# A change to a kernel

A Trainium2 kernel in raw Bass. Each change is traced through the code before it is run; then its result is given, and at the end why.

## The inputs

From the reference program:

~~~python
D_MODEL = 2048
BATCH = 1
SEQ = 128
DEPTH = 1
DEC_BATCH = 1
DEC_SEQ = 256
PAST_LEN = 128
GRID_W = 64
EPS = 1e-6
F32 = jnp.float32
SSD_HEADS = 16
SSD_HEADDIM = 64
SSD_INNER = SSD_HEADS * SSD_HEADDIM
SSD_GROUPS = 4
D_STATE = 64
CONV_W = 5
CHUNK = 128
XBC_DIM = SSD_INNER + 2 * SSD_GROUPS * D_STATE
N_HEADS = 16
KV_HEADS = 4
HEAD_DIM = 64
ATTN_INNER = N_HEADS * HEAD_DIM
KV_INNER = KV_HEADS * HEAD_DIM
Q_BLOCK = 128
ROPE_THETA = 10000.0
POOL_GROUPS = 4
POOL_INNER = 1024
POOL_GROUP_DIM = POOL_INNER // POOL_GROUPS
POOL_WINDOWS = (2, 4, 8, 16)
N_BRANCHES = 3
N_EXPERTS = 16
N_EXPERT_GROUPS = 4
EXPERTS_PER_GROUP = N_EXPERTS // N_EXPERT_GROUPS
TOP_K = 2
D_FF = 512
IN_SPLITS = (SSD_INNER, XBC_DIM, SSD_HEADS, SSD_HEADS, ATTN_INNER, KV_INNER, KV_INNER, POOL_INNER)
D_IN = SSD_INNER + XBC_DIM + 2 * SSD_HEADS + ATTN_INNER + 2 * KV_INNER + POOL_INNER + N_BRANCHES * D_MODEL
kernel_name = 'hybrid_dit_prefix_step'
~~~

The reference program's inputs, by name, type and shape:

~~~text
x_prompt: float32 [1, 128, 2048]
x_sample: float32 [1, 256, 2048]
cache_k: float32 [1, 1, 128, 4, 64]
cache_v: float32 [1, 1, 128, 4, 64]
state_ssd_fwd: float32 [1, 1, 16, 64, 64]
state_ssd_bwd: float32 [1, 1, 16, 64, 64]
c: float32 [1, 2048]
c_ctx: float32 [2048]
w_ada: float32 [1, 2048, 12288]
b_ada: float32 [1, 12288]
norm_mix: float32 [1, 2048]
norm_ffn: float32 [1, 2048]
w_in: float32 [1, 2048, 11296]
conv_w: float32 [1, 5, 1536]
conv_b: float32 [1, 1536]
a_log: float32 [1, 2, 16]
dt_bias: float32 [1, 2, 16]
d_skip: float32 [1, 16]
ssd_norm: float32 [1, 1024]
q_norm: float32 [1, 64]
k_norm: float32 [1, 64]
pool_w: float32 [1, 4, 256, 256]
pool_scale: float32 [1, 1024]
w_ssd_out: float32 [1, 1024, 2048]
w_attn_out: float32 [1, 1024, 2048]
w_pool_out: float32 [1, 1024, 2048]
w_out: float32 [1, 2048, 2048]
w_router: float32 [2048, 16]
b_router: float32 [16]
w_gate_ff: float32 [1, 16, 2048, 512]
w_up_ff: float32 [1, 16, 2048, 512]
w_down_ff: float32 [1, 16, 512, 2048]
norm_final: float32 [2048]
~~~

## The kernel

This version passes the check below. Parts that the changes do not touch are left out, as marked.

~~~python
import contextlib
import concourse.bass as bass
from concourse import mybir
from concourse.bass import ds
import numpy as np
F32 = mybir.dt.float32
F32R = mybir.dt.float32r
I32 = mybir.dt.int32
ACT = mybir.ActivationFunctionType
ALU = mybir.AluOpType
AX = mybir.AxisListType.X
P = 128
D = 2048
KB = D // P
T_CTX, T_LAT, T_PAST = 128, 256, 128
T = T_CTX + T_LAT
SEG = ((0, T_CTX), (T_CTX, T))
EPS = 1e-6
GRID_W = 64
HEADS, KV, HD = 16, 4, 64
SSD_H, SSD_G = 16, 4
NCH = T // P
# ... lines 23 to 31 left out
ADA_START = [0, 4, 1, 5, 2, 6, 3, 7]
# ... lines 33 to 51 left out
    for _ in range(3):
# ... lines 53 to 55 left out
class Net:
    def __init__(self, nc, io):
# ... lines 58 to 61 left out
        self.ident = sb("ident", [P, P], F32)
        self.ones = sb("ones", [P, P], F32)
        self.mods = sb("mods", [P, 96, 2], F32)
# ... lines 65 to 78 left out
        self.bank = [nc.alloc_psum_tensor(f"bank{i}", [P, 512], F32) for i in range(8)]
# ... lines 80 to 109 left out
    def steps(self, dve):
        self.dve_steps.eng = dve
        return self.dve_steps
# ... lines 113 to 129 left out
    def split_high(self, act, k):
# ... lines 131 to 134 left out
        self.nc.scalar.activation(self.whi[:, k % W, :], self.raw[:, n % R, :], ACT.Copy).then_inc(self.hi_done, 1)
# ... lines 136 to 144 left out
    def pe_tile(self, pe, i, body, t, out, xhi, xlo, k0, blocks, between=None):
# ... lines 146 to 148 left out
        for kk in range(8):
            k, c = k0 + kk, slice(kk * P, kk * P + P)
            if kk == 4 and between is not None:
                next(between, None)
# ... lines 153 to 158 left out
def among(own, pattern):
    n = {"own": 0, "ada": 0}
    order = []
    for c in pattern:
        kind = "ada" if c == "a" else "own"
        order.append((kind, n[kind]))
        n[kind] += 1
    assert n == {"own": own, "ada": ADA_BODY}
# ... lines 167 to 173 stand in the diff
        k, c = 2 * a + kk, slice(kk * 512, kk * 512 + 512)
        j = slice(32 * (k % 4), 32 * (k % 4) + 32)
        last = N.nc.tensor.matmul(bank[j, :], N.cst[:, k, :], N.raw[:, n % R, c], start=(k < 4), stop=(k >= KB - 4))
    last.then_inc(N.ada_used, 1)
def cond_fold(N, pe, p):
    s_row, s_fold, s_add = N.ada_sems
    pe.wait_ge(s_row, p + 1)
# ... lines 181 to 193 stand in the diff
    N.wait_landed(pe, n)
    if a == 0:
        pe.wait_ge(N.ada_sems[0], i + N.ada0)
    cond_blocks(N, n, a, N.bank[7])
def ada_row(N, act, i):
    act.wait_ge(N.ada_used, (i + N.ada0 + 1) * ADA_BODY)
    N.nc.scalar.activation(N.ada_rows[:, :], N.bank[7][:, :], ACT.Copy).then_inc(N.ada_sems[0], 1)
def ada_fold(N, pe, i):
    cond_fold(N, pe, i + N.ada0)
# ... lines 203 to 208 stand in the diff
        return iter(())
    def dve(self, dve, st):
        return iter(())
    def pe(self, pe):
        return iter(())
    def pool(self, pool):
        pass
def hold(slots):
    for _ in range(slots):
        yield
class Scan(Side):
    STEPS = 30
    def __init__(self, N):
        self.N = N
        S, keep, sem = N.S, N.keep, N.sem
# ... lines 224 to 227 left out
        after, N.at = N.at, S["xs_at"]
        S["hi"] = self.ohi = keep("ssd_out_hi", [P, 8, T], F32R)
        S["lo"] = self.olo = keep("ssd_out_lo", [P, 8, T], F32R)
        N.at = max(N.at, after)
# ... lines 232 to 234 left out
        S["kf"] = keep("k_all", [P, 2, 512], F32)
# ... lines 236 to 243 left out
        N.at = csb_at
        self.dv, self.du, self.ds, self.dq, self.dp, self.dr, self.dsp = [
            keep("dt_" + n, [32, T], F32) for n in ("v", "u", "s", "q", "p", "r", "sp")]
        N.at = S["ptl_at"] = csb_at
        S["v"] = keep("v_heads", [P, 2, T], F32)
        N.at = N.merged_at
# ... lines 250 to 257 left out
        (self.s_ld, self.s_v, self.s_abs, self.s_exp, self.s_dtr, self.s_tp, self.s_dttok, self.s_aexp, self.s_atok, self.s_cs,
# ... lines 259 to 267 left out
        self.steps = [(g, d) for g in range(SSD_G) for d in range(2)]
# ... lines 269 to 271 left out
    def rows(self, g):
        return slice(64 * (g % 2), 64 * (g % 2) + 64)
    def sp(self, sp):
# ... lines 275 to 288 left out
        for n, (g, d) in enumerate(self.steps):
# ... lines 290 to 302 left out
    def pe(self, pe):
        N, B, nc = self.N, self.N.bank, self.N.nc
# ... lines 305 to 307 left out
        for c in range(NCH):
            last = nc.tensor.transpose(B[7][:, c * 32:c * 32 + 32], self.dsp[:, c * P:(c + 1) * P], N.ident[0:32, 0:32])
# ... lines 310 to 325 left out
        for f in range(2):
            for i in range((4, 2)[f]):
                c, b = (2 * f + i // 2), 8 + i % 2
                last = nc.tensor.transpose(B[5 + f][:, i * P:i * P + P], xs[:, b, c * P:(c + 1) * P], N.ident[:, :])
            last.then_inc(self.s_x2t, 1)
        def turn(n):
            g, d = self.steps[n]
# ... lines 333 to 335 left out
            for c in range(NCH):
                for i in range(2):
                    out = B[7][:, c * 256 + i * P:c * 256 + i * P + P] if c < 2 else B[4][:, 256 + i * P:256 + i * P + P]
                    last = nc.tensor.transpose(out, xs[:, 2 * g + i, c * P:(c + 1) * P], N.ident[:, :])
# ... lines 340 to 349 left out
        for n, (g, d) in enumerate(self.steps):
# ... lines 351 to 359 left out
            if n + 1 < len(self.steps):
# ... lines 361 to 386 left out
    def act(self, act):
        N, B, A = self.N, self.N.bank, self.N.nc.scalar.activation
# ... lines 389 to 393 left out
        A(du[:, :], du[:, :], ACT.Exp, scale=-1.0).then_inc(self.s_exp, 1)
        act.wait_ge(self.s_ld, 80)
        A(self.aexp[:, :], self.aexp[:, :], ACT.Exp).then_inc(self.s_aexp, 1)
        yield from hold(5)
        act.wait_ge(self.s_tp, 1)
        A(self.dttok[:, :, :], B[7][:, 0:96], ACT.Copy).then_inc(self.s_dttok, 1)
        yield from hold(3)
        act.wait_ge(self.s_cs, 3)
        A(cstok[:, :, :], B[7][:, 128:224], ACT.Copy).then_inc(self.s_cstok, 1)
        A(N.rs_t[0:32, :], B[5][0:32, 0:T], ACT.Copy).then_inc(self.s_rows, 1)
        A(N.rs_v[0:32, :], B[6][0:32, 0:T], ACT.Copy).then_inc(self.s_rows, 1)
        yield from hold(self.STEPS - 15)
        act.wait_ge(self.s_x2t, 2)
        A(self.btok[:, 0:2, :], B[5][:, :], ACT.Copy).then_inc(self.s_btok, 1)
        A(self.btok[:, 2, :], B[6][:, 0:256], ACT.Copy).then_inc(self.s_btok, 1)
        act.wait_ge(self.s_cstok, 1)
        def states(n):
            g, d = self.steps[n]
            rows = self.rows(g)
            act.wait_ge(self.s_st, n + 1)
            A(self.stout[rows, g // 2, d, :], B[3][rows, 0:256], ACT.Copy).then_inc(self.s_stout, 1)
        for n, (g, d) in enumerate(self.steps):
# ... lines 416 to 420 left out
            A(ec[rows, :, :], csb[rows, n % 2, :, T_CTX:T], ACT.Exp).then_inc(self.s_ec, 1)
            act.wait_ge(self.s_wsub, n + 1)
            A(self.wt[:, :, :], self.wt[:, :, :], ACT.Exp).then_inc(self.s_wexp, 1)
            act.wait_ge(self.s_ec, n + 1)
            for h in range(4):
                for c in range(NCH):
                    hc = 16 * d + 4 * g + h
                    A(row[:, h, c * P:(c + 1) * P], row[:, h, c * P:(c + 1) * P], ACT.Relu, bias=cstok[:, c, hc:hc + 1],
                      scale=-1.0).then_inc(self.s_d, 1)
            act.wait_ge(self.s_d, 12 * (n + 1))
            A(row, row, ACT.Exp, scale=-1.0).then_inc(self.s_dexp, 1)
# ... lines 432 to 440 left out
        for _ in range(3):
            yield
        for b in range(8):
            act.wait_ge(self.s_norm, b + 1)
            A(self.ohi[:, b, :], z[:, b, :], ACT.Copy, scale=0.5).then_inc(self.s_ohi, 1)
            if b == 3:
                yield
    def dve(self, dve, st):
        N, B, V = self.N, self.N.bank, self.N.nc.vector
# ... lines 450 to 456 left out
        dve.wait_ge(self.s_exp, 1)
        st.chain(V.tensor_scalar(dr[:, :], du[:, :], 2.0, None, ALU.add))
        st.chain(V.reciprocal(dr[:, :], dr[:, :]))
# ... lines 460 to 468 left out
        st.chain(V.scalar_tensor_tensor(out=dp[:, :], in0=dp[:, :], scalar=1.0, in1=ds_[:, :], op0=ALU.add, op1=ALU.mult))
        dve.wait_ge(self.s_v, 1)
        st.chain(V.tensor_scalar(dv[:, :], dv[:, :], 0.0, None, ALU.max))
        V.scalar_tensor_tensor(out=dsp[:, :], in0=dp[:, :], scalar=2.0, in1=dv[:, :], op0=ALU.mult, op1=ALU.add)\
# ... lines 473 to 476 left out
        V.scalar_tensor_tensor(out=cstok[:, :, :], in0=dttok[:, :, :], scalar=-1.0,
                               in1=self.aexp[:, :].unsqueeze(1).to_broadcast([P, NCH, 32]), op0=ALU.mult, op1=ALU.mult)\
# ... lines 479 to 489 left out
        for n, (g, d) in enumerate(self.steps):
            ec, xd, xdd, s1 = self.parts(n)
            rows, gg = self.rows(g), g // 2
            hs = slice(16 * d + 4 * g, 16 * d + 4 * g + 4)
            row = csb[:, n % 2]
            ends = row[:, :, 127:T:P] if d == 0 else row[:, :, 0:T:P]
            pick = slice(0, 2) if d == 0 else slice(0, 3, 2)
# ... lines 497 to 505 left out
            V.tensor_tensor(xd[:, 0:2, :].rearrange("p c (h q) -> p c h q", h=4),
                            B[7][:, :].rearrange("p (c h q) -> p c h q", c=2, h=4),
                            dttok[:, 0:2, hs].unsqueeze(3).to_broadcast([P, 2, 4, HD]), ALU.mult).then_inc(self.s_xd, 1)
            V.tensor_tensor(xd[:, 2, :].rearrange("p (h q) -> p h q", h=4), B[4][:, 256:512].rearrange("p (h q) -> p h q", h=4),
                            dttok[:, 2, hs].unsqueeze(2).to_broadcast([P, 4, HD]), ALU.mult).then_inc(self.s_xd, 1)
# ... lines 511 to 519 left out
            V.tensor_tensor(xdd[:, :, :].rearrange("p c (h q) -> p c h q", h=4),
                            xd[:, pick, :].rearrange("p c (h q) -> p c h q", h=4),
                            self.wt[:, :, :].rearrange("p h c -> p c h").unsqueeze(3).to_broadcast([P, 2, 4, HD]),
                            ALU.mult).then_inc(self.s_xdd, 1)
            dve.wait_ge(self.s_ec, n + 1)
            st.chain(V.tensor_tensor(s1[rows, :].rearrange("p (h q) -> p h q", h=4),
                                     h0[rows, gg, d, :].rearrange("p (h q) -> p h q", h=4),
                                     ec[rows, :, self.END[d]:self.END[d] + 1].to_broadcast([64, 4, HD]), ALU.mult))
# ... lines 528 to 533 left out
            V.tensor_tensor(ec[rows, :, :], ec[rows, :, :],
                            xs[rows, 10 + gg, T_CTX:T].unsqueeze(1).to_broadcast([64, 4, T_LAT]), ALU.mult).then_inc(self.s_cd, 1)
# ... lines 536 to 541 left out
        for _ in range(3):
# ... lines 543 to 559 left out
def mix_phase(N):
# ... lines 561 to 564 left out
    rows = N.ada_rows = N.keep_top("ada_rows", [P, 512], F32)
    N.cond_sum = N.keep_top("cond_sum", [P, 2], F32)
    xt = N.xt = N.merged
    N.at = N.arena
    S = N.S = {}
# ... lines 570 to 577 left out
    N.at = S["xs_at"] - 4 * (PADW - 4) * 4
    acc = N.keep("conv_sums", [P, 2, PADW - 4], F32)
    th = N.keep("conv_tanh", [P, 2, PADW - 4], F32)
    N.at = S["q_at"]
    wdh = N.keep("w_dt_hi", [P, KB, P], F32R)
    wdl = N.keep("w_dt_lo", [P, KB, P], F32R)
    N.at = S["btok_at"]
# ... lines 585 to 591 left out
    z, q, kf, v = S["z"], S["q"], S["kf"], S["v"]
# ... lines 593 to 597 left out
    s_t, s_mhi, s_mlo = [sem("mix" + n) for n in ("_t", "_hi", "_lo")]
# ... lines 599 to 601 left out
    N.ada_sems, N.ada0 = (s_row, s_fold, s_add), chunks
    scan.s_fin = s_fin
    N.evac, N.blk0 = sem("block_evacuated"), blocks
    N.gate_read, N.out_read, N.m0 = sem("gate_bank_read"), sem("out_bank_read"), 0
    B = N.bank
    with nc.Block() as block:
        @block.sync
        def _(sp):
# ... lines 610 to 612 left out
            sp.dma_start(N.ident[:, :], io.ident).then_inc(consts_in, 16)
# ... lines 614 to 625 left out
            beside = scan.sp(sp)
            for n in range(tiles + R, tiles + 2 * blocks + R):
                N.load(sp, n)
                next(beside, None)
            for _ in beside:
                pass
# ... lines 632 to 640 left out
        def _(act):
# ... lines 642 to 645 left out
            A(ctanh[:, :, :], cond[:, :, :], ACT.Tanh, scale=0.5).then_inc(s_tanh, 1)
            def row_copy(p):
                act.wait_ge(N.ada_used, body * (p + 1))
                A(rows[:, :], B[p % 2][:, :], ACT.Copy).then_inc(s_row, 1)
            def mix_high(k):
                act.wait_ge(s_t, 2 * k + 2)
                for g, (a, b) in enumerate(SEG):
                    A(N.hhi[:, k, a:b], tmp[:, k % 4, a:b], ACT.Identity, bias=N.mods[:, k, g:g + 1], scale=1.0)\
# ... lines 654 to 674 left out
            beside = scan.act(act)
            def evacuate(b):
                act.wait_ge(N.used, 2 * b + 2)
                out = B[b % 2][:, 0:T]
                if b < zb:
                    act.wait_ge(s_conv, b + 1)
                    A(pad[:, b % 2, 2:2 + T_CTX], out[:, 0:T_CTX], ACT.Copy)
                    A(pad[:, b % 2, 6 + T_CTX:6 + T], out[:, T_CTX:T], ACT.Copy).then_inc(N.evac, 1)
                elif b < zb + 8:
# ... lines 684 to 686 left out
                    A(q[:, 6 + j % 2, :], out, ACT.Tanh, scale=0.5).then_inc(s_zt, 1)
                    A(z[:, j, :], out, ACT.Copy).then_inc(N.evac, 1)
                else:
# ... lines 690 to 694 left out
                    A(q[:, j, :] if j < 8 else kf[:, j - 8, 0:T] if j < 10 else v[:, j - 10, :], out, ACT.Copy).then_inc(N.evac, 1)
            for s in range(2 * blocks):
                N.act_hi(act, 0, 0, tiles + s)
                if s == 0:
                    A(wdh[:, :, 0:32], wdt[:, :, :], ACT.Copy).then_inc(s_dhi, 1)
                if s % 2 == 0 and s:
                    evacuate(s // 2 - 1)
                if s % 2 == 1 and 5 <= s < 2 * zb + 5:
                    b = (s - 5) // 2
                    act.wait_ge(s_conv, b + 3)
                    A(th[:, b % 2, :], acc[:, b % 2, :], ACT.Tanh, scale=0.5).then_inc(s_xtanh, 1)
                next(beside, None)
            evacuate(blocks - 1)
            for _ in beside:
                pass
        @block.vector
        def _(dve):
# ... lines 712 to 715 left out
            st = N.steps(dve)
# ... lines 717 to 722 left out
            V.reduce_sum(N.cond_sum[:, :], N.ident[:, :].rearrange("p (j c) -> p c j", j=4)[:, 0:2, :], AX).then_inc(s_sumsel, 1)
            def add(p):
                ch = ADA_START[p]
                m = N.mods[:, 4 * ch:4 * ch + 4, :]
                cond_bias(N, dve, p, ch)
                if p % 2 == 1:
                    k = slice(4 * (p // 2), 4 * (p // 2) + 4)
# ... lines 730 to 739 left out
            def mix_low(k):
                dve.wait_ge(s_mhi, 2 * k + 2)
                for g, (a, b) in enumerate(SEG):
                    V.scalar_tensor_tensor(out=N.hlo[:, k, a:b], in0=tmp[:, k % 4, a:b], scalar=N.mods[:, k, g:g + 1],
# ... lines 744 to 763 left out
            beside = scan.dve(dve, st)
            for s in range(2 * blocks):
# ... lines 766 to 796 left out
                next(beside, None)
            for _ in beside:
                pass
        @block.tensor
        def _(pe):
# ... lines 802 to 822 left out
            beside = scan.pe(pe)
            for s in range(2 * blocks):
# ... lines 825 to 838 left out
                next(beside, None)
            for _ in beside:
                pass
# ... lines 842 to 845 left out
def merge_phase(N, ohi, olo, first, name, side=None, lead=0):
# ... lines 847 to 852 left out
    side = side or Side()
    gate_bank, out_bank = N.bank[0][:, 0:T], N.bank[1][:, 0:T]
    with nc.Block() as block:
        @block.sync
        def _(sp):
            beside = side.sp(sp)
            for n in range(N.tile0 - lead, N.tile0 + iters * body):
                N.load(sp, n + R)
                next(beside, None)
            for _ in beside:
                pass
        @block.gpsimd
        def _(pool):
            side.pool(pool)
        @block.scalar
        def _(act):
            beside = side.act(act)
            for s in range(lead):
                N.act_hi(act, 0, 0, s - lead)
                if s % 2 == 1:
                    side.evacuate(act, s // 2, N.tiles_done(0, 0, s - lead))
                next(beside, None)
            for i, t, kind, o in slots:
                if kind == "ada":
                    continue
                N.act_hi(act, i, body, t)
                if o % 3 == 2:
                    m = i * 4 + o // 3
                    act.wait_ge(N.out_read, N.m0 + m + 1)
                    act.wait_ge(N.used, N.own(N.tile(i, body, t)))
# ... lines 883 to 889 stand in the diff
        @block.vector
        def _(dve):
            st = N.steps(dve)
            beside = side.dve(dve, st)
            def merge(i, t, o):
                m = i * 4 + o // 3
                dve.wait_ge(N.gate_read, N.m0 + m + 2)
# ... lines 897 to 904 left out
            for s in range(lead):
                N.dve_lo(dve, 0, 0, s - lead)
                next(beside, None)
            for i, t, kind, o in slots:
                if kind == "ada":
                    continue
                N.dve_lo(dve, i, body, t)
                if before:
                    merge(*before)
# ... lines 914 to 920 stand in the diff
            for _ in beside:
                pass
        @block.tensor
        def _(pe):
            beside = side.pe(pe)
            for s in range(lead):
                if s % 2 == 0:
                    pe.wait_ge(N.evac, N.blk0 + s // 2 + 1)
                N.pe_tile(pe, 0, 0, s - lead, N.bank[s // 2 % 2][:, 0:T], N.hhi, N.hlo, 8 * (s % 2), KB)
                next(beside, None)
            for i, t, kind, o in slots:
                if kind == "ada":
                    ada_product(N, pe, i, body, t, o)
                    continue
# ... lines 935 to 941 stand in the diff
                    pe.wait_ge(N.out_read, N.m0 + m + 1)
                    N.pe_tile(pe, i, body, t, out_bank, ohi, olo, 0, 8, between)
                else:
                    N.pe_tile(pe, i, body, t, gate_bank, N.hhi, N.hlo, 8 * (o % 3), KB, between)
                if o == 0 and i > 0:
                    ada_fold(N, pe, i - 1)
                next(beside, None)
            for _ in beside:
                pass
            ada_fold(N, pe, iters - 1)
    N.tile0 += iters * body
    N.ada0 += iters
    N.m0 += KB
    N.blk0 += lead // 2
class Attention(Side):
    def __init__(self, N):
        self.N = N
        S, keep, sem = N.S, N.keep, N.sem
        self.q, self.kf, self.v = S["q"], S["kf"], S["v"]
        N.at = S["ptl_at"]
        self.ptl = keep("probs_t_lat", [P, 2, 3, T_LAT], F32)
        end, N.at = N.at, S["ptl_at"] + 2 * T * 4
        self.sq = keep("head_squares", [P, 2, T], F32)
        N.at = max(N.at, end)
        self.vt = keep("v_tok", [P, 4, 256], F32)
# ... lines 967 to 970 left out
        end, N.at = N.at, at
        self.pr = keep("probs", [P, 4, T], F32)
        N.at = max(N.at, end)
        self.cos, self.sin = keep("rope_cos", [P, T_LAT], F32), keep("rope_sin", [P, T_LAT], F32)
        self.rot = keep("rope_swap", [P, P], F32)
        self.qkg = keep("qk_gain", [P, 2], F32)
        self.ptc = keep("probs_t_ctx", [P, 2, T_CTX], F32)
        self.mx, self.nmx, self.sm, self.rc = [keep("softmax_" + n, [P, 4], F32) for n in ("max", "bias", "sum", "rec")]
        assert N.at <= S["xs_at"]
        N.at = S["gate_at"]
        self.s_ld, self.s_sq, self.s_sqs, self.s_rs, self.s_bc, self.s_nrm, self.s_rot, self.s_rope, self.s_vT, self.s_v, \
# ... lines 982 to 988 stand in the diff
        io = self.N.io
        for dst, src in ((self.sel[:, :, :], io.head_sel), (self.selt[:, :, :], io.head_sel_t), (self.cos[:, :], io.rope[0]),
                         (self.sin[:, :], io.rope[1]), (self.rot[:, :], io.rope_swap), (self.qkg[:, :], io.qk_gain),
                         (self.kf[:, :, T:512], io.cache_k), (self.vt[:, 3, :], io.cache_v)):
            sp.dma_start(dst, src).then_inc(self.s_ld, 16)
        for _ in range(26):
            yield
        sp.wait_ge(self.s_nrm, 20)
        sp.dma_start(io.kout, self.kf[:, :, 0:T_CTX]).then_inc(self.s_out, 16)
        sp.wait_ge(self.s_v, 2)
        sp.dma_start(io.vout, self.vt[:, 0, :]).then_inc(self.s_out, 16)
        for _ in range(20):
# ... lines 1001 to 1003 left out
    def pe(self, pe):
        N, B, mm, units = self.N, self.N.bank, self.N.nc.tensor.matmul, self.units
        U = len(units)
        pe.wait_ge(self.s_ld, 128)
        for f in range(2):
            for i in range((4, 2)[f]):
                c = 2 * f + i // 2
                last = N.nc.tensor.transpose(B[2 + f][:, i * P:i * P + P], self.v[:, i % 2, c * P:(c + 1) * P], N.ident[:, :])
            last.then_inc(self.s_vT, 1)
        yield
        for b in range(10):
            pe.wait_ge(self.s_sq, b + 1)
            mm(B[4][0:32, 0:T], self.sel[:, b, :], self.sq[:, b % 2, :], start=(b == 0), stop=(b == 9)).then_inc(self.s_sqs, 1)
# ... lines 1017 to 1021 left out
        for i in range(8):
            if i < 5:
                for b in (2 * i, 2 * i + 1):
                    if b >= 2:
                        pe.wait_ge(self.s_nrm, 2 * b - 2)
                    mm(B[2 + b % 2][:, 0:T], self.selt[:, b, :], N.rstd[0:32, :], start=True, stop=True).then_inc(self.s_bc, 1)
            if 2 <= i < 7:
                for b in (2 * i - 4, 2 * i - 3):
                    pe.wait_ge(self.s_nrm, 2 * b + 2)
                    if b >= 2:
                        pe.wait_ge(self.s_rope, b - 1)
                    mm(B[4 + b % 2][:, 0:T_LAT], self.rot[:, :], self.x(b, T_CTX, T), start=True, stop=True)\
# ... lines 1034 to 1067 stand in the diff
        U = len(units)
        for b in range(10):
            if b >= 2:
                act.wait_ge(self.s_sqs, b - 1)
            A(self.sq[:, b % 2, :], self.q[:, b, :] if b < 8 else self.kf[:, b - 8, 0:T], ACT.Square).then_inc(self.s_sq, 1)
            if b == 2:
                act.wait_ge(self.s_vT, 2)
                A(self.vt[:, 0:2, :], B[2][:, :], ACT.Copy).then_inc(self.s_v, 1)
                A(self.vt[:, 2, :], B[3][:, 0:256], ACT.Copy).then_inc(self.s_v, 1)
# ... lines 1077 to 1104 stand in the diff
        U = len(units)
        for _ in range(11):
            yield
        dve.wait_ge(self.s_sqs, 10)
        st.chain(V.tensor_scalar(N.rs_v[0:32, :], B[4][0:32, 0:T], 1.0 / HD, EPS, ALU.mult, ALU.add))
        rsqrt_steps(dve, N.nc, st, N.rs_v[0:32, :], N.rstd[0:32, :], N.rs_t[0:32, :])
        V.sem_inc(self.s_rs, 1)
# ... lines 1112 to 1115 left out
        for i in range(7):
# ... lines 1117 to 1122 left out
            if i >= 2:
                for b in (2 * i - 4, 2 * i - 3):
                    x = self.x(b, T_CTX, T)
                    dve.wait_ge(self.s_rot, b + 1)
                    st.chain(V.tensor_tensor(N.rs_t[:, 0:T_LAT], B[4 + b % 2][:, 0:T_LAT], self.sin[:, :], ALU.mult))
                    st.chain(V.tensor_tensor(x, x, self.cos[:, :], ALU.mult))
                    V.tensor_tensor(x, x, N.rs_t[:, 0:T_LAT], ALU.add).then_inc(self.s_rope, 1)
                    dve.wait_ge(self.s_rope, b + 1)
            yield
        yield
# ... lines 1133 to 1154 stand in the diff
        self.N = N
        N.at = N.arena
        self.s_hi, self.s_lo = N.sem("heads_hi"), N.sem("heads_lo")
    def act(self, act):
        S = self.N.S
        for j in range(8):
            self.N.nc.scalar.activation(S["hi"][:, j, :], S["q"][:, j, :], ACT.Copy).then_inc(self.s_hi, 1)
        yield
    def dve(self, dve, st):
        S = self.N.S
# ... lines 1165 to 1172 left out
class Pooling(Side):
    SUMS, PRODUCTS, HIGH, LOW = (4, 8, 12, 16), (7, 11, 15, 18), (8, 12, 16, 19), (9, 13, 17, 19)
    STEPS = 20
    def __init__(self, N):
        self.N = N
        N.at = N.arena
        S = N.S = {}
# ... lines 1180 to 1182 left out
        self.width = 8 + T_CTX + 8 + T_LAT + 8
        self.at = (8, 8 + T_CTX + 8)
# ... lines 1185 to 1190 left out
        self.s_ld, self.s_dif, self.s_mm, self.s_hi, self.s_lo, self.s_zero = [
            N.sem("po_" + n) for n in ("loads", "diff", "mm", "hi", "lo", "zero")]
    def bank(self, i, e):
        return self.N.bank[2 + 2 * (i % 2) + e][:, 0:T]
# ... lines 1195 to 1202 left out
    def evacuate(self, act, b, done):
        N, (i, j) = self.N, divmod(b, 2)
# ... lines 1205 to 1209 left out
        for (lo, hi), o in zip(SEG, self.at):
            last = N.nc.scalar.activation(self.pad[:, i % 2, j, o:o + hi - lo], N.bank[b % 2][:, lo:hi], ACT.Copy)
        last.then_inc(N.evac, 1)
    def act(self, act):
        for u in range(self.STEPS):
            if u in self.HIGH:
# ... lines 1216 to 1219 left out
                for e in range(2):
                    act.wait_ge(self.s_mm, 2 * i + e + 1)
                    self.N.nc.scalar.activation(self.ohi[:, 2 * g + e, :], self.bank(i, e), ACT.Copy,
                                                scale=self.psc[:, 2 * g + e:2 * g + e + 1]).then_inc(self.s_hi, 1)
            yield
    def dve(self, dve, st):
        V, N = self.N.nc.vector, self.N
# ... lines 1227 to 1245 left out
        def low(i):
            for e in range(2):
                b = 2 * POOL_ORDER[i] + e
                dve.wait_ge(self.s_hi, 2 * i + e + 1)
                V.scalar_tensor_tensor(out=self.olo[:, b, :], in0=self.bank(i, e), scalar=self.psc[:, b:b + 1],
# ... lines 1251 to 1258 left out
    def pe(self, pe):
        for u in range(self.STEPS):
            if u in self.PRODUCTS:
# ... lines 1262 to 1268 left out
                for e in range(2):
                    for k in range(2):
                        last = self.N.nc.tensor.matmul(self.bank(i, e), self.pw[:, 2 * g + k, e * P:(e + 1) * P],
# ... lines 1272 to 1276 left out
def split_merged_phase(N):
    nc = N.nc
    s_hi, s_lo, x_in = N.sem("merged_hi"), N.sem("merged_lo"), N.sem("x_again")
    with nc.Block() as block:
        @block.scalar
        def _(act):
            for b in range(4):
                nc.scalar.activation(N.hhi[:, 4 * b:4 * b + 4, :], N.merged[:, 4 * b:4 * b + 4, :], ACT.Copy, scale=0.5)\
                    .then_inc(s_hi, 1)
        @block.vector
        def _(dve):
            for b in range(4):
                q = slice(4 * b, 4 * b + 4)
# ... lines 1290 to 1299 left out
def rank_steps(st, nc, v, ahead, after, before, rank):
# ... lines 1301 to 1308 left out
    st.chain(nc.vector.reduce_sum(rank, ahead, AX))
# ... lines 1310 to 1318 left out
class Experts:
    def __init__(self, N):
        sb, sem = N.keep, N.sem
        N.at, kept_top, N.top = N.arena, N.top, N.nc.sbuf_usable_end // 32 * 32
        N.gate_w = sb("half_gate_weights", [P, NCH, NE], F32)
        N.slot = sb("slot_in_group", [P, NCH, NG], F32)
        N.most = sb("most_in_group", [P, 1], I32)
        N.iota = sb("slot_numbers", [P, P], F32)
# ... lines 1327 to 1333 left out
        after, N.at = N.at, pick_at
        self.turn = sb("ident_and_w_router", [P, KB, P + NE], F32)
        assert N.at <= place_at
        N.at = place_at
# ... lines 1338 to 1351 left out
        after, N.at = N.at, at
        self.y = sb("y_normed", [P, KB, T], F32)
        self.sq = sb("y_squares", [P, 4, T], F32)
        N.at = at
# ... lines 1356 to 1361 left out
        self.before = sb("index_before", [P, 4, 4], F32)
# ... lines 1363 to 1373 left out
        N.at, N.top = after, kept_top
        names = ("picked", "place_tr", "place", "weights", "weights_sb", "steps", "gathered", "group_hi", "group_lo", "tanh",
                 "silu", "act", "act_tr", "act_hi", "act_lo", "y_hi", "y_lo", "scattered", "x_added", "gate_now", "zero",
                 "squares", "sums", "y", "y_stored")
        (self.s_pick, self.s_ptr, self.s_pl, self.s_w, self.s_ws, self.st_sem, self.s_ga, self.s_gh, self.s_gl, self.s_th,
         self.s_si, self.s_act, self.s_at, self.s_ah, self.s_al, self.s_yh, self.s_yl, self.s_sc, self.s_x,
         self.s_gc, self.s_zero, self.s_sq, self.s_sum, self.s_y, self.s_out) = [sem("ff_" + n) for n in names]
def out_phase(N, E):
    nc, io, xt, B, sem = N.nc, N.io, N.merged, N.bank, N.sem
# ... lines 1383 to 1390 left out
    s_mm, s_h, s_hh, s_hl, s_lg = [sem("out_" + n) for n in ("turned", "h", "h_hi", "h_lo", "logit_parts")]
    s_lt, s_ex, s_gb, s_cu = [sem("out_" + n) for n in ("logits", "exp", "best", "cumsum")]
    units = [(q, c) for q in range(KB // 2) for c in range(NCH)]
# ... lines 1394 to 1396 left out
    scale = N.mods[:, 4 * KB:5 * KB, :]
    shift = N.mods[:, 3 * KB:4 * KB, :]
    def seg(c):
        return 0 if c * P < T_CTX else 1
    with nc.Block() as block:
# ... lines 1402 to 1424 left out
        def _(act):
            A = nc.scalar.activation
            def of_block(m):
# ... lines 1428 to 1431 left out
                for g, (lo, hi) in enumerate(SEG):
                    A(E.u[:, m, lo:hi], xt[:, m, lo:hi], ACT.Copy, scale=N.mod_a[:, m, g:g + 1]).then_inc(s_u, 1)
            for i in range(iters):
                for t, (kind, _o) in enumerate(OUT_ORDER):
# ... lines 1436 to 1439 left out
                    if i == 0 and t == 1:
                        act.wait_ge(s_bt, 1)
                        A(E.rows[:, :], B[5][0:32, 0:P], ACT.Copy).then_inc(s_rows, 1)
                        act.wait_ge(s_mod, 1)
                    if i == 0 and t == 3:
                        A(E.turn[:, :, 0:P], N.ident[:, :].unsqueeze(1).to_broadcast([P, KB, P]), ACT.Copy).then_inc(s_turn, 1)
                    if i == 1 and t == 9:
                        act.wait_ge(s_cs, 1)
                        act.wait_ge(s_zero, 1)
                        A(E.shift[:, :, 0, P:P + NE], two(B[5][:, 0:2 * NE]), ACT.Copy).then_inc(s_cl, 1)
# ... lines 1450 to 1455 left out
            for n, (q, c) in enumerate(units):
                act.wait_ge(s_h, n + 1)
                A(N.hhi[:, 2 * q:2 * q + 2, c * P:(c + 1) * P], E.h[:, n % 4, :, 0:P], ACT.Copy).then_inc(s_hh, 1)
                A(E.lgp[:, c * NE:(c + 1) * NE, 2 * q:2 * q + 2].rearrange("p e a -> p a e"), E.h[:, n % 4, :, P:P + NE], ACT.Copy)\
                    .then_inc(s_lg, 1)
            act.wait_ge(s_lt, 1)
            A(E.ex[:, :], E.lt[:, :], ACT.Exp, scale=-1.0).then_inc(s_ex, 1)
        @block.vector
        def _(dve):
            V = nc.vector
            V.sem_inc(s_x, 4)
            st = N.steps(dve)
            V.scalar_tensor_tensor(out=N.mod_a[:, :, :], in0=scale, scalar=1.0,
# ... lines 1469 to 1477 left out
            for i in range(iters):
                for t, (kind, o) in enumerate(OUT_ORDER):
                    if kind == "own":
                        N.dve_lo(dve, i, body, t)
                    if kind == "own" and o % 2 == 1:
                        m = 4 * i + o // 2
                        dve.wait_ge(N.used, N.tiles_done(i, body, t))
                        for g, (lo, hi) in enumerate(SEG):
                            V.scalar_tensor_tensor(out=xt[:, m, lo:hi], in0=B[m % 2][:, lo:hi], scalar=N.mods[:, 2 * KB + m, g:g + 1],
# ... lines 1487 to 1491 left out
                    if i == 1 and t == 3:
# ... lines 1493 to 1497 left out
                        V.reduce_sum(E.const[:, :], E.lgp[:, 0:2 * NE, :], AX).then_inc(s_cp, 1)
# ... lines 1499 to 1507 left out
            def low(n):
                q, c = units[n]
# ... lines 1510 to 1512 left out
            for n, (q, c) in enumerate(units):
# ... lines 1514 to 1521 left out
            low(len(units) - 2)
            low(len(units) - 1)
            before, bi, sc, ex, wt, rk, sel, gs, gr, gb = E.before, E.bi, E.sc, E.ex, E.wt, E.rk, E.sel, E.gs, E.gr, E.gb
            dve.wait_ge(s_lg, len(units))
            V.reduce_sum(E.lt[:, :], E.lgp[:, :, :], AX).then_inc(s_lt, 1)
            dve.wait_ge(s_ex, 1)
            st.chain(V.tensor_scalar(ex[:, :], ex[:, :], 1.0, None, ALU.add))
            st.chain(V.reciprocal(sc[:, :], ex[:, :]))
# ... lines 1530 to 1535 left out
            st.chain(V.reduce_sum(gs[:, :, :].rearrange("p c g -> p (c g)"), rk[:, :, :], AX))
# ... lines 1537 to 1554 left out
        def _(pe):
            mm = nc.tensor.matmul
            for i in range(iters):
                for t, (kind, o) in enumerate(OUT_ORDER):
# ... lines 1559 to 1566 left out
                    if i == 0 and t == 0:
                        nc.tensor.transpose(B[5][0:32, 0:P], shift.rearrange("p k g -> p (k g)"), N.ident[:, :]).then_inc(s_bt, 1)
                    if i == 1 and t == 5:
                        pe.wait_ge(s_cp, 3)
                        pe.wait_ge(s_rows, 1)
                        mm(B[5][:, 0:2 * NE], N.ones[:, :], E.const[:, :], start=True, stop=True).then_inc(s_cs, 1)
            pe.wait_ge(s_turn, 1)
            for n, (q, c) in enumerate(units):
                bank = B[ring[q % 2][c]]
# ... lines 1576 to 1578 left out
                elif q == 1:
                    pe.wait_ge(s_cl, 1)
                    pe.wait_ge(N.ada_sems[2], N.ada0 + iters)
# ... lines 1582 to 1594 left out
            pe.wait_ge(N.ada_sems[0], N.ada0 + iters)
# ... lines 1596 to 1603 left out
    N.top = nc.sbuf_usable_end // 32 * 32
# ... lines 1605 to 1609 left out
def expert_round(N, E, r):
    nc, B, body = N.nc, N.bank, NG // 2 * len(FF_ORDER)
    A, V = nc.scalar.activation, nc.vector
# ... lines 1613 to 1618 left out
    with nc.Block() as block:
# ... lines 1620 to 1639 left out
        def _(act):
            with in_round(N, act, r):
# ... lines 1642 to 1645 left out
                def out_high(i, half, c):
                    act.wait_ge(N.used, N.tiles_done(i, body, half * GL - 1))
                    A(E.yhi[:, c * 512:(c + 1) * 512], B[2 + c][:, :], ACT.Copy).then_inc(E.s_yh, 1)
                def group(i, half):
                    for t in range(GL):
# ... lines 1651 to 1654 left out
                        for j in range(4):
                            if t == GATE_END[j] + 2:
                                act.wait_ge(N.used, N.tiles_done(i, body, half * GL + GATE_END[j]))
                                act.wait_ge(E.s_si, i * 8 + ((g0 + half) * 4 + j + 1))
                                A(E.th[:, :], B[(0, 7)[j % 2]][:, :], ACT.Tanh, scale=0.5).then_inc(E.s_th, 1)
                            if t == ACT_TR[j]:
                                act.wait_ge(E.s_at, i * 8 + ((g0 + half) * 4 + j + 1))
                                A(E.ahi[j % 2][:, :], B[6][:, :], ACT.Copy).then_inc(E.s_ah, 1)
# ... lines 1663 to 1665 left out
                for g in range(NG):
                    act.wait_ge(E.s_ptr, NG * r + g + 1)
                    A(E.place[:, g + 1, :], B[g][:, 0:T], ACT.Copy).then_inc(E.s_pl, 1)
# ... lines 1669 to 1685 left out
        def _(dve):
            with in_round(N, dve, r):
# ... lines 1688 to 1709 left out
                def add_block(n, m, bank=6):
                    if m == 0:
                        dve.wait_ge(E.s_x, n * 2 + 2)
                    dve.wait_ge(E.s_sc, n + (m + 1))
# ... lines 1714 to 1772 left out
        def _(pe):
            with in_round(N, pe, r):
# ... lines 1775 to 1782 left out
                def scatter(i, half, m, banks=(6,)):
# ... lines 1784 to 1790 left out
                    nc.tensor.matmul(o, E.ylo[:, f], rhs, start=False, stop=True).then_inc(E.s_sc, 1)
# ... lines 1792 to 1805 left out
                def group(i, half):
                    pe.wait_ge(E.s_gl, picked(i, half))
                    for t, (kind, j, u) in enumerate(FF_ORDER):
# ... lines 1809 to 1828 left out
                        if u == 0 and j > 0 and kind != "down" and i * 2 + half < NG - 1:
                            pe.wait_ge(E.s_gl, picked(i, half) + sum(at < t for _b, _t, at in PICKS))
# ... lines 1831 to 1873 left out
    N = Net(nc, io)
# ... lines 1875 to 1879 left out
    N.at = N.arena
# ... lines 1881 to 1895 left out
def lay_out(a):
# ... lines 1897 to 1905 left out
    def beside(order, own, chunk):
# ... lines 1907 to 1912 left out
        return beside(MERGE_ORDER, np.concatenate([g, o], axis=1), ADA_FIRST + 4 * i)
# ... lines 1914 to 1947 left out
        before=np.broadcast_to(np.tri(4, k=-1, dtype=f), (P, 4, 4)),
# ... lines 1949 to 1988 left out
~~~

## The check

Each version is built for the chip and then run in the instruction-level simulator with its race detector on. The run must end, and the outputs must be finite and agree with the reference within bounds. A version can fail by a data race, a semaphore race, a deadlock, NaN or inf, wrong values, a read of memory that it has not written, or a refusal by the build. The simulator fills memory that was never written with NaN and refuses most reads of bytes that still belong to an earlier tile. The race detector takes semaphore waits and drains, with what follows from them, as order. Queue order serves between TensorE's matmuls and transposes, except in the row-tile case below; on another engine it does not order a compute instruction's write after an earlier compute instruction's read, whatever the distance. It also counts as data races, when nothing orders them, two engines on one PSUM bank and 32-partition quadrant, reads included; two matmuls from different row tiles of one tiling mode into one bank and quadrant; and two Pool instructions in which different Q7 cores both read or both write the same 16 partitions, the cores being counted from each operand's start partition. A wait on an engine's compute instruction covers its earlier compute instructions. Most reads of SBUF or PSUM bytes last written under another tensor's name are refused, padding included.

## Change 1, to the kernel above

~~~diff
--- before.py
+++ after.py
@@ -167,7 +167,7 @@
     return order
 MERGE_ORDER = among(12, "ooaao" * 4)
 OUT_ORDER = among(8, "aaoo" * 4)
-SIDE_STEPS = (2, 2, 1)
+FOLD = 504
 MERGE_ADA_END = MERGE_ORDER.index(("ada", ADA_BODY - 1))
 def cond_blocks(N, n, a, bank):
     for kk in range(2):
@@ -181,13 +181,13 @@
     if p:
         pe.wait_ge(s_add, p)
     for q in range(4):
-        last = N.nc.tensor.matmul(N.bank[6][:, 2 * q:2 * q + 2], N.ada_rows[:, q * P:q * P + P], N.cond_sum[:, :], start=True,
+        last = N.nc.tensor.matmul(N.bank[6][:, FOLD + 2 * q:FOLD + 2 * q + 2], N.ada_rows[:, q * P:q * P + P], N.cond_sum[:, :], start=True,
                                   stop=True)
     last.then_inc(s_fold, 1)
 def cond_bias(N, dve, p, ch):
     _s_row, s_fold, s_add = N.ada_sems
     dve.wait_ge(s_fold, p + 1)
-    N.nc.vector.tensor_tensor(N.mods[:, 4 * ch:4 * ch + 4, :], N.bank[6][:, 0:8].rearrange("p (q g) -> p q g", g=2),
+    N.nc.vector.tensor_tensor(N.mods[:, 4 * ch:4 * ch + 4, :], N.bank[6][:, FOLD:FOLD + 8].rearrange("p (q g) -> p q g", g=2),
                               N.b_ada[:, 4 * ch:4 * ch + 4].unsqueeze(2).to_broadcast([P, 4, 2]), ALU.add).then_inc(s_add, 1)
 def ada_product(N, pe, i, body, t, a):
     n = N.tile(i, body, t)
@@ -203,6 +203,8 @@
 def ada_add(N, dve, i):
     cond_bias(N, dve, i + N.ada0, i + N.ada0)
 class Side:
+    def steps(self, tile):
+        return (2, 2, 1)[tile % 3]
     def sp(self, sp):
         return iter(())
     def act(self, act):
@@ -883,7 +885,7 @@
                     nc.scalar.activation(gt[:, :], gate_bank, ACT.Tanh, scale=0.5).then_inc(N.gate_read, 1)
                 if t == MERGE_ADA_END + 1:
                     ada_row(N, act, i)
-                for _ in range(SIDE_STEPS[o % 3]):
+                for _ in range(side.steps(12 * i + o)):
                     next(beside, None)
             for _ in beside:
                 pass
@@ -914,7 +916,7 @@
                 before = (i, t, o) if o % 3 == 2 else None
                 if o == 2 and i > 0:
                     ada_add(N, dve, i - 1)
-                for _ in range(SIDE_STEPS[o % 3]):
+                for _ in range(side.steps(12 * i + o)):
                     next(beside, None)
             merge(*before)
             ada_add(N, dve, iters - 1)
@@ -935,7 +937,7 @@
                 m = i * 4 + o // 3
                 if lead and m == 0 and o % 3 != 1:
                     pe.wait_ge(N.evac, N.blk0 + lead // 2 + (1 if o == 0 else 2))
-                between = beside if SIDE_STEPS[o % 3] == 2 else None
+                between = beside if side.steps(12 * i + o) == 2 else None
                 if o % 3 == 0:
                     pe.wait_ge(N.gate_read, N.m0 + m + 1)
                 if o % 3 == 2:
@@ -982,7 +984,9 @@
             self.s_out = [sem("at_" + n) for n in ("loads", "sq", "sqs", "rs", "bc", "nrm", "rot", "rope", "vT", "v", "out")]
         self.s_sc, self.s_mx, self.s_nmx, self.s_exp, self.s_rc, self.s_p, self.s_pt, self.s_pte, self.s_pv, self.s_o = [
             sem("at_" + n) for n in ("scores", "max", "bias", "exp", "rec", "probs", "probsT", "probsT_read", "pv", "o")]
-        self.units = [(j, a, t) for j in range(8) for a in range(2) for t in range(3)]
+        self.units = [(j, t) for j in range(8) for t in range(3)]
+    def steps(self, tile):
+        return (2, 2, 1)[tile % 3] if tile < 13 else 1
     def x(self, b, lo, hi):
         return self.q[:, b, lo:hi] if b < 8 else self.kf[:, b - 8, lo:hi]
     def sp(self, sp):
@@ -1034,34 +1038,42 @@
                         .then_inc(self.s_rot, 1)
             yield
         pe.wait_ge(self.s_rope, 10)
-        for u in range(U + 5):
+        for u in range(U + 3):
+            w = u - 2
+            if 0 <= w < U:
+                for a in range(2):
+                    pe.wait_ge(self.s_p, 2 * w + a + 1)
+                    if w >= 1:
+                        pe.wait_ge(self.s_pte, 2 * w + a - 1)
+                    for i in range(1 if units[w][1] == 0 else 3):
+                        last = N.nc.tensor.transpose(B[(4, 6)[a]][:, i * P:i * P + P], self.pr[:, 2 * (w % 2) + a, i * P:i * P + P],
+                                                     N.ident[:, :])
+                    last.then_inc(self.s_pt, 1)
             if u < U:
-                j, a, t = units[u]
-                kb, r = j // 4, slice(64 * a, 64 * a + 64)
-                if u >= 2:
-                    pe.wait_ge(self.s_exp, u - 1)
-                keys = self.kf[r, kb, 0:T_CTX] if t == 0 else self.kf[r, kb, T_CTX:512]
-                mm(B[2 + u % 2][:, 0:(T_CTX if t == 0 else T)], self.q[r, j, t * P:(t + 1) * P], keys, start=True, stop=True)\
-                    .then_inc(self.s_sc, 1)
+                j, t = units[u]
+                if u >= 1:
+                    pe.wait_ge(self.s_exp, 2 * u)
+                for a in range(2):
+                    kb, r = j // 4, slice(64 * a, 64 * a + 64)
+                    keys = self.kf[r, kb, 0:T_CTX] if t == 0 else self.kf[r, kb, T_CTX:512]
+                    mm(B[2 + a][:, 0:(T_CTX if t == 0 else T)], self.q[r, j, t * P:(t + 1) * P], keys, start=True, stop=True)\
+                        .then_inc(self.s_sc, 1)
             w = u - 3
-            if 0 <= w < U:
-                pe.wait_ge(self.s_p, w + 1)
-                if w >= 1:
-                    pe.wait_ge(self.s_pte, w)
-                for i in range(1 if units[w][2] == 0 else 3):
-                    last = N.nc.tensor.transpose(B[4][:, i * P:i * P + P], self.pr[:, w % 4, i * P:i * P + P], N.ident[:, :])
-                last.then_inc(self.s_pt, 1)
-            w = u - 5
-            if 0 <= w < U and units[w][2] == 2:
-                j, a, _t = units[w]
-                pe.wait_ge(self.s_pte, w + 1)
-                if j >= 1 and a == 0:
+            if 0 <= w < U and units[w][1] == 2:
+                j, _t = units[w]
+                pe.wait_ge(self.s_pte, 2 * w + 2)
+                if j >= 1:
                     pe.wait_ge(self.s_o, j)
-                o, vc = B[5][64 * a:64 * a + 64, :], (j // 4) * P + 64 * a
-                mm(o[:, 0:T_CTX], self.vt[:, 0, vc:vc + 64], self.ptc[:, a, :], start=True, stop=True)
-                for i in range(3):
-                    last = mm(o[:, T_CTX:T], self.vt[:, 1 + i, vc:vc + 64], self.ptl[:, a, i, :], start=(i == 0), stop=(i == 2))
-                last.then_inc(self.s_pv, 1)
+                for i in range(4):
+                    for a in range(2):
+                        o, vc = B[5][64 * a:64 * a + 64, :], (j // 4) * P + 64 * a
+                        if i == 0:
+                            last = mm(o[:, 0:T_CTX], self.vt[:, 0, vc:vc + 64], self.ptc[:, a, :], start=True, stop=True)
+                        else:
+                            last = mm(o[:, T_CTX:T], self.vt[:, i, vc:vc + 64], self.ptl[:, a, i - 1, :], start=(i == 1),
+                                      stop=(i == 3))
+                        if i == 3:
+                            last.then_inc(self.s_pv, 1)
             yield
     def act(self, act):
         N, B, A, units = self.N, self.N.bank, self.N.nc.scalar.activation, self.units
@@ -1077,28 +1089,31 @@
             yield
         for _ in range(12):
             yield
-        for u in range(U + 5):
-            w = u - 3
+        for u in range(U + 4):
+            w = u - 4
+            if 0 <= w < U and units[w][1] == 2:
+                act.wait_ge(self.s_pv, 2 * units[w][0] + 2)
+                A(self.q[:, units[w][0], :], B[5][:, 0:T], ACT.Copy).then_inc(self.s_o, 1)
+            if u < U:
+                n = T_CTX if units[u][1] == 0 else T
+                for a in range(2):
+                    c = 2 * (u % 2) + a
+                    act.wait_ge(self.s_nmx, 2 * u + a + 1)
+                    if u >= 2:
+                        act.wait_ge(self.s_pt, 2 * u + a - 3)
+                    A(self.pr[:, c, 0:n], B[2 + a][:, 0:n], ACT.Exp, bias=self.nmx[:, c:c + 1], scale=HD ** -0.5,
+                      accum_out=self.sm[:, c:c + 1]).then_inc(self.s_exp, 1)
+            w = u - 2
             if 0 <= w < U:
-                j, a, t = units[w]
-                act.wait_ge(self.s_pt, w + 1)
-                if w // 3 >= 2:
-                    act.wait_ge(self.s_pv, w // 3 - 1)
-                if t == 0:
-                    A(self.ptc[:, a, :], B[4][:, 0:P], ACT.Copy).then_inc(self.s_pte, 1)
-                else:
-                    A(self.ptl[:, a, :, (t - 1) * P:t * P], B[4][:, 0:T], ACT.Copy).then_inc(self.s_pte, 1)
-            if u < U:
-                act.wait_ge(self.s_nmx, u + 1)
-                if u >= 4:
-                    act.wait_ge(self.s_pt, u - 3)
-                n = T_CTX if units[u][2] == 0 else T
-                A(self.pr[:, u % 4, 0:n], B[2 + u % 2][:, 0:n], ACT.Exp, bias=self.nmx[:, u % 4:u % 4 + 1], scale=HD ** -0.5,
-                  accum_out=self.sm[:, u % 4:u % 4 + 1]).then_inc(self.s_exp, 1)
-            w = u - 5
-            if 0 <= w < U and w % 6 == 5:
-                act.wait_ge(self.s_pv, w // 3 + 1)
-                A(self.q[:, w // 6, :], B[5][:, 0:T], ACT.Copy).then_inc(self.s_o, 1)
+                j, t = units[w]
+                for a in range(2):
+                    act.wait_ge(self.s_pt, 2 * w + a + 1)
+                    if j >= 1:
+                        act.wait_ge(self.s_pv, 2 * j)
+                    if t == 0:
+                        A(self.ptc[:, a, :], B[(4, 6)[a]][:, 0:P], ACT.Copy).then_inc(self.s_pte, 1)
+                    else:
+                        A(self.ptl[:, a, :, (t - 1) * P:t * P], B[(4, 6)[a]][:, 0:T], ACT.Copy).then_inc(self.s_pte, 1)
             yield
     def dve(self, dve, st):
         N, B, V, units = self.N, self.N.bank, self.N.nc.vector, self.units
@@ -1133,22 +1148,25 @@
         for u in range(U + 1):
             w = u - 1
             if w >= 0:
-                n = T_CTX if units[w][2] == 0 else T
-                c = slice(w % 4, w % 4 + 1)
-                dve.wait_ge(self.s_exp, w + 1)
-                V.reciprocal(self.rc[:, c], self.sm[:, c]).then_inc(self.s_rc, 1)
-                dve.wait_ge(self.s_rc, w + 1)
-                V.tensor_scalar(self.pr[:, w % 4, 0:n], self.pr[:, w % 4, 0:n], self.rc[:, c], None, ALU.mult)\
-                    .then_inc(self.s_p, 1)
+                n = T_CTX if units[w][1] == 0 else T
+                for a in range(2):
+                    k = 2 * (w % 2) + a
+                    c = slice(k, k + 1)
+                    dve.wait_ge(self.s_exp, 2 * w + a + 1)
+                    V.reciprocal(self.rc[:, c], self.sm[:, c]).then_inc(self.s_rc, 1)
+                    dve.wait_ge(self.s_rc, 2 * w + a + 1)
+                    V.tensor_scalar(self.pr[:, k, 0:n], self.pr[:, k, 0:n], self.rc[:, c], None, ALU.mult).then_inc(self.s_p, 1)
             if u < U:
-                n = T_CTX if units[u][2] == 0 else T
-                c = slice(u % 4, u % 4 + 1)
-                dve.wait_ge(self.s_sc, u + 1)
-                V.reduce_max(self.mx[:, c], B[2 + u % 2][:, 0:n], AX).then_inc(self.s_mx, 1)
-                dve.wait_ge(self.s_mx, u + 1)
-                if u >= 4:
-                    dve.wait_ge(self.s_exp, u - 3)
-                V.tensor_scalar(self.nmx[:, c], self.mx[:, c], -(HD ** -0.5), None, ALU.mult).then_inc(self.s_nmx, 1)
+                n = T_CTX if units[u][1] == 0 else T
+                for a in range(2):
+                    k = 2 * (u % 2) + a
+                    c = slice(k, k + 1)
+                    dve.wait_ge(self.s_sc, 2 * u + a + 1)
+                    V.reduce_max(self.mx[:, c], B[2 + a][:, 0:n], AX).then_inc(self.s_mx, 1)
+                    dve.wait_ge(self.s_mx, 2 * u + a + 1)
+                    if u >= 2:
+                        dve.wait_ge(self.s_exp, 2 * u + a - 3)
+                    V.tensor_scalar(self.nmx[:, c], self.mx[:, c], -(HD ** -0.5), None, ALU.mult).then_inc(self.s_nmx, 1)
             yield
 class HeadsSplit(Side):
     def __init__(self, N):
~~~

### Trace

1. Hunks in order.
 - `SIDE_STEPS` goes. `FOLD = 504` arrives.
 - `cond_fold` writes `N.bank[6]` columns 504..511 and `cond_bias` reads them (formerly 0..7).
 - `Side.steps(tile)` is added and used by the ACT, DVE and PE loops of `merge_phase`, with tile 12*i+o.
 - Attention: `units` becomes 24 pairs (j, t). `steps` gives 1 per tile from tile 13.
 - PE: scores go to banks 2 and 3 (by a), transposes to banks 4 and 6 (by a), PV to bank 5 with the halves interleaved.
 - ACT: exp, the copies from banks 4 and 6, and the bank 5 copy, with new counts on `s_nmx`, `s_exp`, `s_pt`, `s_pv`, `s_pte`.
 - DVE: max, bias, reciprocal and scale per a, slots 2*(u%2)+a.

2. Step totals. Tiles 0..11 give 4*(2+2+1)=20, tile 12 gives 2, and tiles 13..47 give 35, so 57. ACT's preamble is 10+12=22 yields, so its unit loop begins at tile 13 and its 28 trips fit in 35. The PE and DVE preambles have left-out lines, so their offsets are not fully printed. `for _ in beside: pass` drains any rest.

3. `FOLD` range: 504 + 2*3 + 2 = 512, the end of the 512-column bank. The read `FOLD:FOLD + 8` matches the write. The four fold matmuls each have `start=True`, which clears the bank's bits, but in `merge_phase` nothing accumulates in bank 6, as the transposes do not accumulate. Data stays intact.

4. Scores. At u, PE waits `s_exp >= 2*u`, so both exps of unit u-1 have read banks 2 and 3. Each exp waited `s_nmx`, which follows the DVE max, so that read is done too. The two matmuls use row tiles 0 and 64 but different banks (2 and 3), so the row-tile rule is not met.

5. Probability slots. Unit u, half a, uses slot 2*(u%2)+a, last used by u-2. ACT waits `s_pt >= 2u+a-3`, which is 2(u-2)+a+1, the transpose of exactly that slot. At u=2, a=0 the value is 1. DVE's bias write waits `s_exp >= 2u+a-3`, again unit u-2. `sm` is rewritten only after `s_pt`, which follows `s_p` and so the reciprocal. These close.

6. Transpose banks between PE and ACT. For w, a=0, PE waits `s_pte >= 2w-1`, the bank 4 copy of w-1. For a=1 it waits 2w, the bank 6 copy of w-1. Each bank is therefore emptied before it is overwritten.

7. PV. `s_pte >= 2w+2` at t=2 covers all copies of head pair j. Bank 5 reuse waits `s_o >= j`. The a=0 group writes partitions 0..63 and a=1 writes 64..127. The PSUM page of the Trainium skill has `first_mm` clear bits only in the quadrants written, so the interleaved groups do not disturb each other. The context group is complete when i=1 restarts. `ptc`/`ptl` rewriting waits `s_pv >= 2*j`.

8. Deadlock question: PV of j-1 is at PE u=3j+2, and ACT's copy of w=3j, which waits for it, is at ACT u=3j+2. PE there needs `s_pte >= 6j`, from ACT u=3j+1, and `s_exp >= 2u`, from ACT u-1. `s_o` j is raised at ACT u=3j+3 and awaited at PE u=3j+5. No cycle appears.

9. Bank 6 now has two users: the fold (PE writes, DVE reads) and the a=1 transposes (PE writes, ACT reads). First pair: fold write against ACT's copy. The fold for i=2 follows `pe_tile` of tile 24. ACT issues `act_hi` of tile 24 after its side step of tile 23. If `pe_tile` waits on that high half (those lines are left out), ACT's earlier copies are complete. With equal offsets (tile 13 is u=0), PE has transposed up to w=8 and ACT has copied up to w=8. This pair appears closed.

10. Second pair: DVE's `cond_bias` read of bank 6 against later transposes. `ada_add(N, dve, i - 1)` stands at o == 2, at tile 26 for i=2, between DVE's side step d of tile 25 and step d+1. With equal offsets d=12.
 - Before the read, DVE in step 12 waited `s_sc >= 26`, the scores of PE step 12, which come after the transposes of w=10. Those are therefore ordered before it.
 - PE step 13 transposes w=11, with `B[(4, 6)[a]]` being bank 6 for a=1. Its waits are `s_p >= 24`, raised by DVE in step 12 (w=11), before `ada_add`; and `s_pte >= 22`, ACT's copies of w=10.
 - No wait there names `s_add`. In `merge_phase` that semaphore is awaited only in the next `cond_fold` (`pe.wait_ge(s_add, p)`).

11. Could tile traffic order it? PE step 13 runs after `pe_tile` of tile 26. That tile needs its low half, which DVE issues before `ada_add`. Its `out_read` wait is for an earlier merge; at tile 26 `before` was None on entry, so no merge runs there. The first tile that needs DVE work after `ada_add` is tile 29, and PE step 13 comes before it. In the other direction, `ada_add` waits `s_fold` only, which precedes step 13 on PE. So neither side waits for the other.

12. Does an unknown offset rescue it? In general PE step d+1 needs `s_p` only from DVE step d, and `ada_add` needs `s_sc` only from PE step d. Ordering through tile 29 would need PE step d at tile 28 while DVE waits for it at tile 25. PE's tile 28 would then need its low half, which is queued behind that DVE wait, a deadlock. So no workable offset closes it.

13. Size of the exposure. Columns 0..383 against 504..511 are disjoint, but both accesses span all 128 partitions of bank 6. The PSUM page states that a TensorE write and a VectorE read on one bank and quadrant collide even at disjoint columns. ACT's copy of w=11 from bank 6 follows that transpose. At i=1 (tile 14, about u=1) there is no transpose yet, so the first meeting is at i=2; i=3 (tile 38, w=23) repeats it.

14. Weighing. Counts, slots and PV groups hold, and no deadlock, stale read or illegal operand shows. The bank 6 sharing between `cond_bias` and the a=1 transposes has no ordering wait, and the detector counts that as a data race. Moving the fold to column 504 separates bytes, not banks. The forecast is a data race in bank 6; the left-out `pe_tile` and `dve_lo` lines are the remaining doubt.

Verdict before the run: it fails with a data race (chance of passing: 10 in 100).

### Result

The version failed with a data race.

~~~text
PsumBankConflict: PSUM bank conflict (core 0): Activation READ(bank6) and the earlier PE WRITE(bank6) both use PSUM bank 6, partitions 0-31, and nothing orders them: the earlier instruction is PE instruction #2793 and engine Activation is only synchronized with PE instructions through #2765.
Prior Instruction I-6552 :  PE Matmult out=[dt.float32@bank6_set+510:[[512, 128], [1, 2]]] in=[dt.float32@cond_sum_67_set:[[2, 128], [1, 2]], dt.float32@ada_rows_66_set+384:[[512, 128], [1, 128]]] start_tensor_calc=True stop_tensor_calc=True tile_size=(128, 128) tile_position=(0, 0)  update:S[ada_fold]++1
Current Instruction I-4650 : ACT Activation wait:S[at_pv]>=6 out=[dt.float32@probs_t_ctx_4214_set+128:[[256, 128], [1, 128]]] in=[dt.float32@bank6_set:[[512, 128], [1, 128]], 0, 1, 0] func=ActivationFunctionType.Copy  update:S[at_probsT_read]++1
~~~

## Trying a fix

The ACT copy of w=9, a=1 (`at_pv`>=6, so j=3) reads bank 6 ordered only after PE #2765; the fold matmul q=3 (column 510) is PE #2793. The gap of 28 likely is 24 matmuls of tile 24 plus 4 of the fold, so PE finished u=11 at tile 23 while ACT reaches u=11 at tile 24. Step 9 closed this pair by assuming equal offsets. `B[(4, 6)[a]]` set it off by sharing the fold's bank. Step 10's pair, `cond_bias` against later transposes, is the same slip. A repair can keep the fold out of the attention banks. Bank 1 idles between an out tile's merge and the next out tile, so `out_read` before the fold and `s_add` before out tile o == 2 bound it without tying the side steps together.

~~~diff
--- before.py
+++ after.py
@@ -176,5 +176,5 @@
         last = N.nc.tensor.matmul(bank[j, :], N.cst[:, k, :], N.raw[:, n % R, c], start=(k < 4), stop=(k >= KB - 4))
     last.then_inc(N.ada_used, 1)
-def cond_fold(N, pe, p):
+def cond_fold(N, pe, p, bank=6):
     s_row, s_fold, s_add = N.ada_sems
     pe.wait_ge(s_row, p + 1)
@@ -182,11 +182,11 @@
         pe.wait_ge(s_add, p)
     for q in range(4):
-        last = N.nc.tensor.matmul(N.bank[6][:, FOLD + 2 * q:FOLD + 2 * q + 2], N.ada_rows[:, q * P:q * P + P], N.cond_sum[:, :], start=True,
+        last = N.nc.tensor.matmul(N.bank[bank][:, FOLD + 2 * q:FOLD + 2 * q + 2], N.ada_rows[:, q * P:q * P + P], N.cond_sum[:, :], start=True,
                                   stop=True)
     last.then_inc(s_fold, 1)
-def cond_bias(N, dve, p, ch):
+def cond_bias(N, dve, p, ch, bank=6):
     _s_row, s_fold, s_add = N.ada_sems
     dve.wait_ge(s_fold, p + 1)
-    N.nc.vector.tensor_tensor(N.mods[:, 4 * ch:4 * ch + 4, :], N.bank[6][:, FOLD:FOLD + 8].rearrange("p (q g) -> p q g", g=2),
+    N.nc.vector.tensor_tensor(N.mods[:, 4 * ch:4 * ch + 4, :], N.bank[bank][:, FOLD:FOLD + 8].rearrange("p (q g) -> p q g", g=2),
                               N.b_ada[:, 4 * ch:4 * ch + 4].unsqueeze(2).to_broadcast([P, 4, 2]), ALU.add).then_inc(s_add, 1)
 def ada_product(N, pe, i, body, t, a):
@@ -199,8 +199,8 @@
     act.wait_ge(N.ada_used, (i + N.ada0 + 1) * ADA_BODY)
     N.nc.scalar.activation(N.ada_rows[:, :], N.bank[7][:, :], ACT.Copy).then_inc(N.ada_sems[0], 1)
-def ada_fold(N, pe, i):
-    cond_fold(N, pe, i + N.ada0)
-def ada_add(N, dve, i):
-    cond_bias(N, dve, i + N.ada0, i + N.ada0)
+def ada_fold(N, pe, i, bank=6):
+    cond_fold(N, pe, i + N.ada0, bank)
+def ada_add(N, dve, i, bank=6):
+    cond_bias(N, dve, i + N.ada0, i + N.ada0, bank)
 class Side:
     def steps(self, tile):
@@ -916,9 +916,9 @@
                 before = (i, t, o) if o % 3 == 2 else None
                 if o == 2 and i > 0:
-                    ada_add(N, dve, i - 1)
+                    ada_add(N, dve, i - 1, 1)
                 for _ in range(side.steps(12 * i + o)):
                     next(beside, None)
             merge(*before)
-            ada_add(N, dve, iters - 1)
+            ada_add(N, dve, iters - 1, 1)
             for _ in beside:
                 pass
@@ -943,13 +943,18 @@
                 if o % 3 == 2:
                     pe.wait_ge(N.out_read, N.m0 + m + 1)
+                    if o == 2 and i > 0:
+                        pe.wait_ge(N.ada_sems[2], i + N.ada0)
                     N.pe_tile(pe, i, body, t, out_bank, ohi, olo, 0, 8, between)
                 else:
                     N.pe_tile(pe, i, body, t, gate_bank, N.hhi, N.hlo, 8 * (o % 3), KB, between)
                 if o == 0 and i > 0:
-                    ada_fold(N, pe, i - 1)
+                    pe.wait_ge(N.out_read, N.m0 + m + 1)
+                    ada_fold(N, pe, i - 1, 1)
                 next(beside, None)
             for _ in beside:
                 pass
-            ada_fold(N, pe, iters - 1)
+            pe.wait_ge(N.out_read, N.m0 + KB + 1)
+            ada_fold(N, pe, iters - 1, 1)
+            pe.wait_ge(N.ada_sems[2], N.ada0 + iters)
     N.tile0 += iters * body
     N.ada0 += iters
~~~

During the merge phases bank 6 then holds only transposes. The fold follows the last merge's read of bank 1, and the next out tile follows `cond_bias`. DVE issues `dve_lo` of tile o == 2 before `ada_add`, so the new wait should add no cycle. The remaining risks are the left-out increments of `out_read`, whose final count is taken as `N.m0 + KB + 1`, and a second attention fault that the first race hid. Both look smaller than the evidence for the repair. Chance of passing: 82 in 100.

The patched version passed the check.

The run confirms that with the fold in bank 1 the check passes, and that the counts guessed for the left-out `out_read` increments can be met; the patched version was not run on a chip. The patch cures the fault. It adds two orders: the fold now waits for the merge's read, and the next out tile for `ada_add`. Keeping the fold out of the attention banks is one repair, not the only kind that the rule allows: waits that order the fold after ACT's copies, and the later transposes after `cond_bias`, would also satisfy it where they close no cycle. The closing `s_add` wait on PE was not tested alone, nor was the DVE pair.

## Why change 1 failed

The deciding rule is in the check and the PSUM page of the Trainium skill: a TensorE write and a ScalarE read on one bank and quadrant collide, disjoint columns included. An overlap would harm a chip too (not run).

`ada_fold` waits `s_row` and `s_add`, nothing about `s_pte`. Before the change the probability transposes used only `B[4]`, so ACT's copies of them did not touch bank 6. `FOLD` separates columns, not banks.

The trace in hindsight. The outcome was reached by another pair than the reported one: the trace chose DVE's read against later transposes. The decision was step 10.

Step 9, "PE has transposed up to w=8" and "This pair appears closed": PE had finished u=11, w=9, and this pair failed.

Step 11, "PE step 13 runs after `pe_tile` of tile 26": u=11 precedes the fold, so u=13 follows tile 25.

Step 12, "no workable offset closes it": the argument skips d=10, where PE step 11 precedes the fold and PE step 12 waits `s_p` 22 from DVE step 11, behind `ada_add`. That offset is probably a deadlock: ACT's exp of u=11, at tile 24, would wait for DVE step 11, at tile 26, while `dve_lo` of tile 25 (left out) likely needs ACT's later `act_hi` of tile 25. So the conclusion is not shown false, only its proof incomplete.

Step 13, "there is no transpose yet": with PE's lead, PE's side step of tile 14 is u=2, which transposes w=0, so i=1 was not ruled out by that.

Steps 9 to 11 guessed equal offsets from left-out preambles. Whether the DVE pair raced in the failing version stays undecided; in the patched version its two accesses are in different banks. The message bears out that PE led; that the lead is one step rests on the 24 matmuls taken for tile 24, whose lines are left out.

To carry over. When a change gives a PSUM bank a second user and different engines meet in one of its quadrants, check that waits, direct or through other engines, order them in both directions, including the new reader's last copy before the old writer's next write. Disjoint columns do not help, and an assumed equal pace of the engines' side steps closes nothing.
